# A change to a kernel

A Trainium2 kernel in Tile. Each change is traced through the code before it is run; then its result is given, and at the end why.

## The inputs

From the reference program:

~~~python
D_MODEL = 1024
BATCH = 1
SEQ = 256
DEPTH = 2
N_MEM = 256
EPS = 1e-6
CHUNK = 128
N_BRANCH = 4
S5_WIDTH = 512
S5_GROUP = 16
S5_GROUPS = S5_WIDTH // S5_GROUP
S5_STATE = 64
S5_DT_MIN = 1e-3
S5_DT_MAX = 1e-1
SSD_HEADS = 8
SSD_HEAD_DIM = 64
SSD_WIDTH = SSD_HEADS * SSD_HEAD_DIM
SSD_GROUPS = 2
SSD_HEADS_PER_GROUP = SSD_HEADS // SSD_GROUPS
SSD_STATE = 64
SSD_CONV = 4
SSD_CONV_DIM = SSD_WIDTH + 2 * SSD_GROUPS * SSD_STATE
RET_HEADS = 8
RET_HEAD_DIM = 64
RET_WIDTH = RET_HEADS * RET_HEAD_DIM
ROPE_BASE = 10000.0
LRU_WIDTH = 512
LRU_BLOCKS = 8
LRU_BLOCK = LRU_WIDTH // LRU_BLOCKS
LRU_CONV = 4
LRU_C = 8.0
SECTION_WIDTHS = (S5_WIDTH, SSD_WIDTH, SSD_CONV_DIM, SSD_HEADS,
                  RET_WIDTH, RET_WIDTH, RET_WIDTH, RET_WIDTH,
                  LRU_WIDTH, LRU_WIDTH, N_BRANCH * D_MODEL)
IN_TOTAL = sum(SECTION_WIDTHS)
BRANCH_WIDTH = 512
XA_HEADS = 4
XA_HEAD_DIM = D_MODEL // XA_HEADS
D_FF = 2816
N_EXPERTS = 8
TOP_K = 2
D_FF_EXPERT = 3584
~~~

The reference program's inputs, by name, type and shape:

~~~text
x: float32 [1, 256, 1024]
mem: float32 [1, 256, 1024]
positions: int32 [1, 256]
norm_mix: float32 [2, 1024]
w_in: float32 [2, 1024, 8968]
b_gate: float32 [2, 4096]
s5_lam_re: float32 [2, 32, 64]
s5_lam_im: float32 [2, 32, 64]
s5_b_re: float32 [2, 32, 64, 16]
s5_b_im: float32 [2, 32, 64, 16]
s5_c_re: float32 [2, 32, 16, 64]
s5_c_im: float32 [2, 32, 16, 64]
s5_d: float32 [2, 32, 16]
s5_log_dt: float32 [2, 32]
s5_w_glu: float32 [2, 512, 512]
ssd_conv_w: float32 [2, 4, 768]
ssd_conv_b: float32 [2, 768]
ssd_dt_bias: float32 [2, 8]
ssd_a_log: float32 [2, 8]
ssd_d: float32 [2, 8]
ssd_norm: float32 [2, 512]
ret_norm: float32 [2, 512]
lru_conv_w: float32 [2, 4, 512]
lru_conv_b: float32 [2, 512]
lru_wa: float32 [2, 8, 64, 64]
lru_ba: float32 [2, 512]
lru_wx: float32 [2, 8, 64, 64]
lru_bx: float32 [2, 512]
lru_lam: float32 [2, 512]
w_branch: float32 [2, 4, 512, 1024]
w_out: float32 [2, 1024, 1024]
norm_xa: float32 [2, 1024]
norm_mem: float32 [2, 1024]
xa_wq: float32 [2, 1024, 1024]
xa_wk: float32 [2, 1024, 1024]
xa_wv: float32 [2, 1024, 1024]
xa_wo: float32 [2, 1024, 1024]
norm_ffn: float32 [2, 1024]
ffn_w1: float32 [1, 1024, 2816]
ffn_w3: float32 [1, 1024, 2816]
ffn_w2: float32 [1, 2816, 1024]
moe_router: float32 [1, 1024, 8]
moe_w1: float32 [1, 8, 1024, 3584]
moe_w3: float32 [1, 8, 1024, 3584]
moe_w2: float32 [1, 8, 3584, 1024]
norm_final: float32 [1024]
~~~

## The kernel

This version passes the check below. Parts that the changes do not touch are left out, as marked.

~~~python
import math
from contextlib import ExitStack
from types import SimpleNamespace
import numpy as np
import concourse.bass as bass
import concourse.tile as tile
from concourse import mybir
F32 = mybir.dt.float32
F32R = mybir.dt.float32r
I32 = mybir.dt.int32
AF = mybir.ActivationFunctionType
ALU = mybir.AluOpType
AX = mybir.AxisListType
PSUM = bass.MemoryType.PSUM
P = 128
T = 256
D = 1024
EPS = 1e-6
NL = 2
MB = 33
SPARE = 3
MSP = 4
CAP = 19
RAW, WHI, WLO, LEAD = 6, 5, 4, 2
# ... lines 25 to 30 stand in the diff
C_SCW, C_SCB, C_LCW, C_LCB, C_BA, C_BX, C_LAM, C_SN, C_RN, C_SD, C_AL, C_DTB, C_S5D = (
    0, 24, 30, 46, 50, 54, 58, 62, 66, 70, 74, 82, 90)
NP = 106
N_MIX, N_XA, N_MEM, N_FFN, N_FIN = 0, 2, 4, 6, 8
K_ID, K_TI, K_TS, K_IO, K_SEL, NK = 0, 128, 256, 384, 512, 1536
def f(ap):
    return ap.bitcast(F32)
# ... lines 38 to 44 left out
class Parts:
    def __init__(self, nb):
        self.nb = nb
        self.hi, self.lo = {}, {}
        self.ready = [Event() for _ in range((nb + 3) // 4)]
    def h(self, k, s=slice(None)):
        return self.hi[k // 4][:, k % 4, s]
    def l(self, k, s=slice(None)):
        return self.lo[k // 4][:, k % 4, s]
    def hs(self, k, n):
        return self.hi[k // 4][:, k % 4:k % 4 + n, :]
    def ls(self, k, n):
        return self.lo[k // 4][:, k % 4:k % 4 + n, :]
# ... lines 58 to 60 left out
def together(gens):
    gens = [g for g in gens if g is not None]
    while gens:
        gens = [g for g in gens if next(g, 0) is None]
        if gens:
            yield
class Users:
    def __init__(self, jobs, tiles):
        self.left, self.tiles = len(jobs), tiles
        for j in jobs:
            j.uses.append(self)
class Job:
    def __init__(self, w, c0, n, kb, banks, mm, evac=None, need=None, start=None):
        self.w, self.c0, self.n, self.kb, self.banks = w, c0, n, kb, banks
        self.mm, self.evac, self.start = mm, evac, start
        self.need = need or (lambda k: ())
# ... lines 77 to 82 stand in the diff
class Engine:
    def __init__(self, eng, key, loom):
        self.eng, self.key, self.loom = eng, key, loom
    def __getattr__(self, name):
        fn = getattr(self.eng, name)
        def call(out, *a, **k):
            self.loom.charge(self.key, name, out, a, k)
            return fn(out, *a, **k)
        return call
SETS = {AF.Gelu_apprx_tanh: ("gelu",), AF.Sqrt: ("sqrt",), AF.Silu: ("silu",), AF.Sin: ("sin", "silu"), AF.Exp: ("exp",),
        AF.Tanh: ("exp", "gelu", "silu")}
class Loom:
    LANES = dict(norm=(0.2, 22.06), evac=(0.6, 1046.56), s5=(0.0, 3.12), q=(0.4, 3.12), a=(0.2, 2.0), b=(0.2, 3.12))
    BUSY = 5.5
    def __init__(self):
        self.clk = dict(pe=0.0, dve=0.0, act=0.0, pool=0.0, dma=0.0)
        self.lanes = {n: dict(q=[], cur=None, wait=(), ready=0.0) for n in self.LANES}
        self.now = 0.0
        self.t0 = self.end = 0.0
        self.set = self.last = None
        self.side = 4
        self.tiles = self.want = 0
        self.signals = []
        self.acc = []
    def charge(self, key, name, out, a, k):
        n = out.free_size()
        ins = [x for x in a if isinstance(x, bass.AP)]
# ... lines 110 to 115 stand in the diff
            if s and self.set not in s:
                self.set = s[0]
                c += 1.28
        elif key == "pool":
            c = 0.25 + n * (0.0022 if name == "tensor_tensor" else 0.0009 if name == "memset" else 0.0035)
        elif key == "dma":
            self.clk["dma"] = max(self.clk["dma"], self.now) + out.partition_size() * out.free_nbytes() / 360e3
            self.end = max(self.end, self.clk["dma"] + 2.0)
            return
        else:
            n = max([n] + [x.free_size() for x in ins[:1]])
            fast = name in ("tensor_scalar", "tensor_copy") and not psum
            c = 0.07 + n * (0.0063 if name == "reciprocal" else 0.00052 if fast else 0.00104) + 0.06 * psum
            if any(x.tensor.name == self.last for x in ins):
                c += 0.13
            self.last = out.tensor.name
# ... lines 132 to 134 left out
    def spawn(self, lane, gen):
        e = Event()
        self.lanes[lane]["q"].append((gen, e))
        return e
    def signal(self, e):
        self.signals.append(e)
    def stage(self, ln):
        gen, e = ln["cur"]
        self.t0 = self.end = max(ln["ready"], 0.0)
        self.signals = []
        try:
            y = next(gen)
# ... lines 147 to 152 left out
        ln["ready"], ln["wait"] = end, ()
# ... lines 154 to 159 left out
    def pump(self):
        again = True
        while again:
            again = False
            for rank, (n, (early, queue)) in enumerate(self.LANES.items()):
                ln = self.lanes[n]
                while True:
# ... lines 167 to 170 left out
                    if any(w.t is None for w in ln["wait"]):
                        break
                    if ln["wait"]:
                        ln["ready"] = max([ln["ready"]] + [w.t for w in ln["wait"]])
# ... lines 175 to 177 left out
                    if ln["ready"] > self.now + early or max(self.clk["dve"], self.clk["act"]) > self.now + queue:
                        break
                    self.stage(ln)
                    self.now = max(self.now, self.clk["pe"])
                    again = True
    def until(self, cond):
        self.pump()
        n = 0
        while not cond():
            self.now += 0.25
            self.pump()
            n += 1
            assert n < 4000, f"the order waits for itself at {self.now:.0f}: {[(x, v['cur'] and v['cur'][0].__name__, len(v['wait'])) for x, v in self.lanes.items()]}, {self.tiles} tiles, {self.side} banks"
    def wait(self, events):
        self.until(lambda: all(e.t is not None and e.t <= self.now + 0.1 for e in events))
    def banks(self, n):
        while self.side < n:
            yield
        self.side -= n
    def drain(self):
        self.until(lambda: all(v["cur"] is None and not v["q"] for v in self.lanes.values()))
class Stream:
    def __init__(self, k, items):
        self.k, self.items = k, items
        self.flat = [(j, c) for j in items if isinstance(j, Job) for c in j.chunks()]
# ... lines 203 to 216 stand in the diff
                t = k.m("rawm")
            t = t[:, :nk * j.n]
            k.loom.clk["dma"] = max(k.loom.clk["dma"], k.loom.now) + nk * j.n * 1.43e-3
            k.nc.sync.eng.dma_start(t.rearrange("p (k n) -> p k n", k=nk), src.rearrange("(k p) n -> p k n", p=P))
            self.loaded.append((t, k.loom.clk["dma"] + 2.0, own))
    def high(self):
        k, lm = self.k, self.k.loom
        t, at, _ = self.loaded[len(self.his)]
        hi = k.wh.tile([P, 1024], F32R, tag="whi", name=k.name("whi"))[:, :t.shape[1]]
        lm.t0 = lm.end = max(at, lm.now)
        k.nc.scalar.activation(hi, t, AF.Copy)
        self.his.append((hi, lm.end + 0.1))
# ... lines 229 to 235 stand in the diff
        self.his[i] = None
# ... lines 237 to 248 stand in the diff
        while len(self.ready) <= min(i + self.lead, len(self.flat) - 1):
            n = len(self.ready)
            at = self.loaded[n][1]
            if at > lm.now:
                if n > i:
                    break
                lm.until(lambda: lm.now >= at)
            self.split(n)
            self.load()
    def run(self):
        k, lm = self.k, self.k.loom
        i = 0
        for it in self.items:
            if not isinstance(it, Job):
                it()
                lm.pump()
                continue
            if it.start:
                it.start()
            it.begin.t = lm.now
            acc = None
            for k0, nk in it.chunks():
                self.ahead(i)
                lm.pump()
                if acc is None:
                    while sum(b for b, _ in lm.acc) + it.banks > 4:
                        lm.wait([lm.acc.pop(0)[1]])
                    acc = [k.acc_bank() for _ in range(it.banks)]
                hi, lo, at = self.ready[i]
# ... lines 278 to 286 stand in the diff
                if not u.left:
                    k.free(u.tiles)
            if it.evac:
                self.emit(it, acc)
            else:
                it.out.t = lm.now
    def emit(self, it, acc):
        lm = self.k.loom
        end = Event()
        end.t = lm.now + 0.2
        def gen():
            yield end
            yield from self.k.room(it.room)
            r = it.evac(acc)
            if r is not None:
                yield from r
            lm.signal(it.out)
        lm.acc.append((it.banks, lm.spawn("evac", gen())))
class Trunk:
    def __init__(self, ctx, tc, a):
        self.tc, self.a = tc, a
        self.loom = Loom()
        raw = tc.nc
        self.raw = raw
        self.nc = SimpleNamespace(**{n: Engine(getattr(raw, n), key, self.loom) for n, key in (
            ("tensor", "pe"), ("vector", "dve"), ("scalar", "act"), ("gpsimd", "pool"), ("sync", "dma"))})
        pool = lambda nm, bufs, **kw: ctx.enter_context(tc.tile_pool(name=nm, bufs=bufs, **kw))
        self.cst = pool("cst", 1)
        self.sm = pool("sm", 2)
        self.accp, self.sidep = pool("acc", 4, space=PSUM), pool("side", 4, space=PSUM)
        self.mp = pool("m", MB)
        self.wr, self.wh, self.wl = pool("wr", RAW), pool("wh", WHI), pool("wl", WLO)
        self.n = 0
        self.has = {n: Event() for n in ("decay", "rope", "bias", "s5")}
    def name(self, s):
        self.n += 1
        return f"{s}_{self.n}"
    def acc_bank(self):
        return self.accp.tile([P, 512], F32, tag="acc", name=self.name("acc"))
    def bank(self):
        yield from self.loom.banks(1)
        return self.sidep.tile([P, 512], F32, tag="side", name=self.name("ps"))
    def warm(self, n):
        ps = yield from self.bank()
        for _ in range(n):
            self.nc.tensor.matmul(ps[:, :P], self.ident, self.ident, start=True, stop=True)
        self.drop()
    def two_banks(self):
        yield from self.loom.banks(2)
        return [self.sidep.tile([P, 512], F32, tag="side", name=self.name("ps")) for _ in range(2)]
    def drop(self, n=1):
        self.loom.side += n
    def m(self, what, dt=F32):
        self.loom.tiles += 1
        assert self.loom.tiles <= MB, f"no tile is left for {what} at {self.loom.now:.0f}"
        return self.mp.tile([P, 1024], dt, tag="m", name=self.name(what))
    def free(self, n=1):
        self.loom.tiles -= n
    def room(self, n):
        self.loom.want += n
        while self.loom.tiles + n > MB:
            yield
        self.loom.want -= n
    def m4(self, what, dt=F32):
        return self.m(what, dt).rearrange("p (b t) -> p b t", b=4)
    def alloc(self, x, i, what):
        x.hi[i], x.lo[i] = self.m4(what + "h", F32R), self.m4(what + "l", F32R)
    def small(self, n, tag, dt=F32, bufs=None):
        return self.sm.tile([P, n], dt, tag=tag, name=self.name(tag), **({"bufs": bufs} if bufs else {}))
# ... lines 356 to 376 left out
        self.scr, self.used = self.m("scr"), 0
# ... lines 378 to 407 left out
        for _ in range(3):
# ... lines 409 to 482 left out
    def sincos(self, out, x, n, eng):
# ... lines 484 to 491 left out
        x2 = x[:, None, :].to_broadcast([P, 2, n])
        eng.tensor_scalar(r, k, -c1, None, op0=ALU.mult)
        eng.tensor_tensor(v(r), v(r), x2, op=ALU.add)
# ... lines 495 to 523 left out
    def derive_s5(self):
# ... lines 525 to 527 left out
        self.used = 0
        v = lambda t: t.rearrange("p (l n) -> p l n", l=NL)
        g = lambda nm: c.tile([P, n2], F32, name=nm)
        step, th, mag, lrs = (self.scratch(n2) for _ in range(4))
        lr, li = (v(self.lam[:, i * n2:i * n2 + n2]) for i in range(2))
        yield from self.exp_acc(step, self.lam[:, 2 * n2:], n2, eng)
        eng.tensor_tensor(v(lrs), lr, v(step), op=ALU.mult)
        eng.tensor_tensor(v(th), li, v(step), op=ALU.mult)
# ... lines 536 to 584 left out
        self.used = 0
# ... lines 586 to 599 left out
        ct, st = self.rope = [c.tile([P, 2, 64], F32, name=f"rope{i}") for i in range(2)]
# ... lines 601 to 604 left out
    def split(self, hi, lo, src, scale=None):
        nc = self.nc
        if scale is None:
            nc.scalar.activation(hi, src, AF.Copy)
            yield
            nc.vector.tensor_tensor(lo, src, f(hi), op=ALU.subtract)
        else:
            nc.scalar.activation(hi, src, AF.Copy, scale=scale)
            yield
            nc.vector.scalar_tensor_tensor(lo, src, scale, f(hi), op0=ALU.mult, op1=ALU.subtract)
    def mm3(self, out, xh, xl, wh, wl, start, stop):
        mm = self.nc.tensor.matmul
        mm(out, xh, wh, start=start, stop=False)
        mm(out, xh, wl, start=False, stop=False)
        mm(out, xl, wh, start=False, stop=stop)
    def lin_tm(self, w, n0, n1, x, kb, ev, extra=None, after=(), free=0):
        jobs = []
        for nb, c0 in enumerate(range(n0, n1, 512)):
            n = min(512, n1 - c0)
            def mm(acc, k, wh, wl, nb=nb, n=n):
                for t in range(2):
                    s = slice(t * P, t * P + P)
                    self.mm3(acc[t][:, :n], x.h(k, s), x.l(k, s), wh, wl, k == 0, k == kb - 1 and extra is None)
                    if k == kb - 1 and extra is not None:
                        extra(nb, acc[t][:, :n])
# ... lines 630 to 636 left out
    def lin_fm(self, w, n0, n1, x, kb, ev, free=0):
        jobs = []
        for c0 in range(n0, n1, 512):
            n = min(512, n1 - c0)
            bs = (n + P - 1) // P
            def mm(acc, k, wh, wl, n=n, bs=bs):
                for b in range(bs):
                    m = min(P, n - b * P)
                    o = slice(b * P, b * P + m)
                    out = acc[b // 2][:m, b % 2 * T:b % 2 * T + T]
                    for i, (ww, xx) in enumerate(((wh, x.h(k)), (wh, x.l(k)), (wl, x.h(k)))):
                        self.nc.tensor.matmul(out, ww[:, o], xx, start=(k == 0 and b % 2 == 0 and i == 0),
                                              stop=(k == kb - 1 and i == 2), skip_group_check=True)
# ... lines 650 to 657 left out
    def norm(self, wi, src, events, x, keep=None):
# ... lines 659 to 686 left out
    def to_fm(self, n, x, nb=8, scale=None, b0=0, what="x"):
# ... lines 688 to 707 left out
    def s5_tables(self, l):
# ... lines 709 to 724 left out
        while k < 64:
# ... lines 726 to 728 left out
            if 2 * k < 64:
                nk = [self.small(16, f"ek{i}")[:, :, None] for i in range(2)]
# ... lines 731 to 735 left out
    def s5_ops(self, l, q):
# ... lines 737 to 740 left out
        B = z1[:, 0:256].rearrange("p (i b h) -> p i b h", i=4, b=4)
# ... lines 742 to 783 left out
        C0 = tc_[:, 512:768].rearrange("p (i b h) -> p i b h", i=2, b=4)
# ... lines 785 to 805 left out
        ps = (yield from self.bank()).rearrange("p (b n) -> p b n", b=4)
# ... lines 807 to 824 left out
    def s5(self, l, U, ready, ys):
        ops, tb = [None] * 4, []
        built, done = [Event() for _ in range(4)], [Event() for _ in range(4)]
# ... lines 828 to 848 left out
    def s5_quarter(self, l, q, tb, ops, U, ys):
# ... lines 850 to 873 left out
        a_, b_ = slice(0, 63), slice(1, 64)
# ... lines 875 to 893 left out
    def s5_in(self, U):
        nc = self.nc
        def ev(b0, ps, n):
            if not U:
                U.append(self.m("s5u").rearrange("p (a c) -> p a c", a=16))
            Uv = U[0].rearrange("p (q b) c -> p q b c", b=4)
            for q in range(4):
                for j in range(4):
                    src = ps[32 * q:32 * q + 32, :, j::4]
                    dst = Uv[32 * (3 - j):32 * (3 - j) + 32, q, b0:b0 + 2, :]
                    nc.scalar.copy(dst, src)
        return ev
    def s5_glu(self, l, ys, yout):
# ... lines 907 to 915 left out
        def ev(b0, ps, n):
            if not b0:
                self.alloc(yout, 0, "y5")
            tg = self.m("s5tg")[:, 0:512].rearrange("p (b t) -> p b t", b=2)
            nc.scalar.activation(tg, ps, AF.Tanh, scale=0.5)
            yield
            nc.vector.scalar_tensor_tensor(tg, tg, 1.0, ys[0][:, b0:b0 + 2, :], op0=ALU.add, op1=ALU.mult)
            yield from self.split(yout.hs(b0, 2), yout.ls(b0, 2), tg, scale=0.5)
            self.free()
            if b0:
                self.free()
                self.loom.signal(yout.ready[0])
# ... lines 928 to 1006 left out
    def ssd(self, l, w_in, x, yout):
        nc = self.nc
        mm = nc.tensor.matmul
        s = {}
        def ev(b0, ps, n):
            if b0 == 6:
                df = self.m("dtf")[:8, :T]
                nc.vector.tensor_copy(df, ps[:8, 0, :])
                yield
                for t in range(2):
                    nc.tensor.transpose(ps[:, 1, 8 * t:8 * t + 8], df[:, t * P:t * P + P], self.ident[:8, :8])
                self.free()
                yield
                s["dt"] = self.small(16, "ddt", bufs=1)
                nc.vector.tensor_copy(s["dt"], ps[:, 1, :16])
                return
            if b0 == 0:
                s["x"] = self.m4("ds")
            if b0 == 4:
                s["bc"] = self.m("dbc").rearrange("p (b t) -> p b t", b=4)
            xc = s["x"][:, b0:b0 + 2, :] if b0 < 4 else s["bc"][:, 0:2, :]
            yield from self.conv(xc, ps, b0, l, C_SCW, C_SCB)
            yield
            if b0 < 4:
                th = self.m("dth")[:, 0:512].rearrange("p (b t) -> p b t", b=2)
            else:
                th = s["bc"][:, 2:4, :]
            nc.scalar.activation(th, xc, AF.Tanh, scale=0.5)
            yield
            nc.vector.scalar_tensor_tensor(xc, th, 1.0, xc, op0=ALU.add, op1=ALU.mult)
            if b0 < 4:
                self.free()
# ... lines 1039 to 1105 left out
        def task():
# ... lines 1107 to 1125 left out
            for b0 in range(0, 4, 2):
                py = (yield from self.bank()).rearrange("p (b t) -> p b t", b=2)
                for b in range(2):
                    for i in range(2):
# ... lines 1130 to 1132 left out
                        kw = dict(skip_group_check=True)
# ... lines 1134 to 1150 left out
            for t in range(2):
                for b in range(4):
                    mm(pq[:, t:t + 1], zt[:, b, t * P:t * P + P], self.ones, start=(b == 0), stop=(b == 3))
            self.free()
            yield from self.room(2)
            self.alloc(yout, 0, "yd")
            for b in range(4):
                yield from self.split(yout.h(b), yout.l(b), y[:, b, :], scale=self.hn[:, l, b:b + 1])
# ... lines 1159 to 1161 left out
            self.drop()
            self.rs = self.small(2, "drs")
            self.rsqrt2(self.rs, ss)
            self.loom.signal(yout.ready[0])
        return jx, jz, task
    def ret(self, l, w_in, x, yout):
        nc = self.nc
        mm = nc.tensor.matmul
        hv = lambda ap: ap.rearrange("p (h e) -> p h e", h=8)
        s = {}
        def evr(w):
            def ev(nb, t, ps, n):
                ct, st = self.rope
                if not t:
                    s["a" + w] = self.m(f"ra{w}").rearrange("p (t n) -> p t n", t=2)
                A = s["a" + w][:, t, :]
                src = hv(ps)
                B = self.m("rb")[:, 0:512]
                nc.vector.tensor_tensor(hv(A), src, ct[:, t, None, :].to_broadcast([P, 8, 64]), op=ALU.mult)
                for hf in range(2):
# ... lines 1182 to 1188 stand in the diff
            if not t:
                s["v"] = self.m("rv").rearrange("p (t n) -> p t n", t=2)
            nc.scalar.copy(s["v"][:, t, :], ps)
        def evg(nb, t, ps, n):
            if not t:
                s["g"] = self.m("rsg").rearrange("p (t n) -> p t n", t=2)
            sg = s["g"][:, t, :]
# ... lines 1196 to 1201 left out
        def to_heads(w):
            A = s["a" + w]
            yield from self.room(1)
            fm = s[w] = self.m4(f"rf{w}")
            for b0 in range(0, 4, 2):
                ps = (yield from self.bank()).rearrange("p (b t) -> p b t", b=2)
                for b in range(2):
                    for t in range(2):
                        nc.tensor.transpose(ps[:, b, t * P:t * P + P], A[:, t, (b0 + b) * P:(b0 + b) * P + P],
                                            self.ident)
                yield
                nc.scalar.copy(fm[:, b0:b0 + 2, :], ps)
                self.drop()
            self.free()
            yield
        def scores():
            yield from self.room(5)
            dtab = [self.m4("rdt") for _ in range(2)]
# ... lines 1220 to 1304 left out
    def gate(self, l, br, x, w_in):
# ... lines 1306 to 1310 left out
        def ev(nb, t, ps, n):
            if t not in tg:
                tg[t] = self.m("tg")
            nc.scalar.activation(tg[t][:, nb * 512:nb * 512 + 512], ps, AF.Tanh, scale=0.5)
        c0 = SEC["gate"] + br * D
        return tg, self.lin_tm(w_in, c0, c0 + D, x, 8, ev, extra=bias, after=(self.has["bias"],))
    def branch(self, l, br, y, tg, merged, first):
        nc = self.nc
        done = []
        def ev(nb, t, ps, n):
            if t not in merged:
                merged[t] = self.m("merged")
            o = slice(nb * 512, nb * 512 + 512)
            g, m = tg[t][:, o], merged[t][:, o]
            one = br == first[nb] and br != 1
            nc.vector.scalar_tensor_tensor(m if one else g, g, 1.0, ps, op0=ALU.add, op1=ALU.mult)
            if one:
                pass
            elif br == first[nb]:
                nc.vector.tensor_scalar(m, g, self.rs[:, t:t + 1], None, op0=ALU.mult)
            elif br != 1:
                nc.vector.tensor_tensor(m, m, g, op=ALU.add)
            else:
                nc.vector.scalar_tensor_tensor(m, g, self.rs[:, t:t + 1], m, op0=ALU.mult, op1=ALU.add)
            done.append(t)
            if len(done) == 4:
                self.free(2)
# ... lines 1338 to 1340 left out
        self.nc.vector.tensor_tensor(h, h, ps, op=ALU.add)
    def mixing(self, l, events, order):
        a, lm = self.a, self.loom
        w_in = a["w_in"][l]
        x = Parts(8)
        yl, yd, yr, y5 = (Parts(4) for _ in range(4))
# ... lines 1347 to 1355 left out
        first = [min(range(4), key=lambda br: order.index(f"{l}b{br}{h}")) for h in "ab"]
# ... lines 1357 to 1365 left out
        jobs = dict(x=jx, gl=jgl, bc=jb[:1], dt=jb[1:], u=ju, q=jq, k=jk, z=jz, v=jv, g=jg)
# ... lines 1367 to 1376 left out
        jobs.update(glu=glu, outa=out[:1], outb=out[1:], norm=spawn("norm", self.norm(N_MIX + l, self.h_tiles(), events, x)),
                    lru=spawn("a", lru()), ssd=spawn("b", ssd()), ret=spawn("a", ret()), build=spawn("s5", build),
                    run=spawn("q", run) + spawn("q", glu_task()), merge=spawn("norm", merge()))
        return {f"{l}{n}": j for n, j in jobs.items()}, [j.out for j in out]
    def mem_jobs(self, l):
        nc = self.nc
        x = [Parts(8), Parts(8)] if l else [Parts(8)] * 2
        kk, vv = {}, {}
# ... lines 1385 to 1406 left out
    def cross(self, l, events, jk, jv, k, v):
        nc, a, lm = self.nc, self.a, self.loom
        mm = nc.tensor.matmul
# ... lines 1410 to 1476 left out
        jobs = dict(xq0=jq[:1], xq1=jq[1:], xo0=wo[:1], xo1=wo[1:], xa=[lambda: lm.spawn("a", task())],
                    xnorm=[lambda: lm.spawn("norm", self.norm(N_XA + l, self.h_tiles(), events, x))])
        return {f"{l}{n}": j for n, j in jobs.items()}, [j.out for j in wo]
    def ffn(self, l, x):
        nc, a, lm = self.nc, self.a, self.loom
        w1, w3, w2 = (a[f"ffn_w{i}"][0] for i in (1, 3, 2))
        hid = Parts(FF // P)
        items, jobs = [], []
        for c0 in range(0, FF, 512):
            w = min(512, FF - c0)
            s = {}
            def ev1(nb, t, ps, n, s=s):
                if not t:
                    s["h"] = self.m("ht").rearrange("p (t n) -> p t n", t=2)
                nc.scalar.activation(s["h"][:, t, :n], ps, AF.Silu)
            def ev3(nb, t, ps, n, s=s):
                ht = s["h"][:, t, :n]
                nc.vector.tensor_tensor(ht, ht, ps, op=ALU.mult)
# ... lines 1495 to 1505 left out
    def moe(self, l, events):
        nc, a, lm = self.nc, self.a, self.loom
        mm = nc.tensor.matmul
        st = SimpleNamespace()
        x = Parts(8)
        st.routed, st.weighted, st.scaled, st.placed = (Event() for _ in range(4))
        st.parts = Event(), Event()
# ... lines 1513 to 1553 left out
        def ev(acc):
            lf = self.m("lf")
            nc.scalar.copy(lf[:NE, :T], acc[0][:NE, 0:T])
            yield
            for t in range(2):
                nc.tensor.transpose(acc[0][:, T + t * NE:T + t * NE + NE], lf[:NE, t * P:t * P + P], self.ident[:NE, :NE])
            self.free()
            yield from self.warm(W3)
            yield
            st.lg = self.small(2 * NE, "lg", bufs=1)
            nc.vector.tensor_copy(st.lg, acc[0][:, T:T + 2 * NE])
        job = Job(a["moe_router"], 0, NE, 8, 1, logits, ev, need=lambda k: (x.ready[k // 4],))
        job.room = 1
        Users([job], 4)
        def route():
# ... lines 1569 to 1572 left out
            sel, comb, slot = (mp.tile([P, 2, NE], F32, name=n) for n in ("sel2", "comb", "slot"))
# ... lines 1574 to 1604 left out
            nc.vector.tensor_tensor(comb, comb, mx[:, :, None].to_broadcast([P, 2, NE]), op=ALU.mult)
            lm.signal(st.weighted)
            yield 20.0
            ps = yield from self.bank()
            nc.tensor.transpose(ps[:2 * NE, 0:P], slot.rearrange("p t e -> p (t e)"), self.ident)
            yield
            m1, m2 = self.small(1, "m1", bufs=1), self.small(1, "m2", bufs=1)
            nc.vector.tensor_reduce(m1[:2 * NE], ps[:2 * NE, 0:P], axis=AX.X, op=ALU.max)
            yield
            nc.tensor.transpose(ps[:1, P:P + 2 * NE], m1[:2 * NE], self.ident[:2 * NE, :2 * NE])
            yield
            st.most = mp.tile([P, 1], I32, name="most")
            nc.vector.tensor_reduce(m2[:1], ps[:1, P:P + 2 * NE], axis=AX.X, op=ALU.max)
            nc.vector.tensor_copy(st.most[:1], m2[:1])
            self.drop()
# ... lines 1620 to 1624 left out
        return keep(), [before], [after, job], st
    def experts(self, st):
        nc, a, lm = self.nc, self.a, self.loom
        mm = nc.tensor.matmul
        nb = FE // 512
        b_ = SimpleNamespace()
        gathered = [[Event(), Event()] for _ in range(NE)]
# ... lines 1632 to 1644 stand in the diff
        def gather(es):
# ... lines 1646 to 1652 stand in the diff
            for t in range(2):
                for i, e in enumerate(es):
                    nc.vector.tensor_scalar(G[:, i, t, :], self.iota, st.slot[:, t, e:e + 1], None, op0=ALU.is_equal)
            lm.signal(st.placed)
            yield
# ... lines 1658 to 1675 stand in the diff
            for i, e in enumerate(es):
                ps = yield from self.bank()
                for t in range(2):
                    nc.tensor.transpose(ps[:, t * P:t * P + P], f(G[:, i, t, :]), self.ident)
                yield
                nc.scalar.copy(b_.G[:, e % 4, :], ps[:, 0:T])
                self.drop()
# ... lines 1683 to 1742 stand in the diff
        late = []
        for e in range(NE):
# ... lines 1745 to 1765 stand in the diff
            s.cap = 1
        s.run()
        self.loom.drain()
    def final(self, done):
        nc, h = self.nc, self.h_tiles()
        yield from self.room(3)
        w, n = self.m("nw"), [self.m(f"n{t}") for t in range(2)]
        nc.sync.dma_start(w, self.a["norms"][N_FIN:N_FIN + 1, :].partition_broadcast(P))
        ss, sc, rs = self.small(4, "e_ss", bufs=1), self.small(2, "n_ss"), self.small(2, "n_rs")
        a, b = slice(0, 512), slice(512, D)
        yield done[0]
# ... lines 1777 to 1781 left out
        yield done[1]
# ... lines 1783 to 1787 left out
        nc.vector.tensor_scalar(sc, sc, 2.0 ** 26 / D, EPS * 2.0 ** 26, op0=ALU.mult, op1=ALU.add)
# ... lines 1789 to 1799 left out
def trunk(tc, a):
    with ExitStack() as ctx:
        k = Trunk(ctx, tc, a)
        lm = k.loom
# ... lines 1804 to 1808 left out
        ready = ()
        for l in range(NL):
            task, jk, jv, kk, vv = k.mem_jobs(l)
# ... lines 1812 to 1819 left out
            more, ready = k.mixing(l, ready, order)
            steps.update(more)
            more, ready = k.cross(l, ready, jk, jv, kk, vv)
# ... lines 1823 to 1827 left out
        task, pre, job, st = k.moe(NL - 1, ready)
# ... lines 1829 to 1831 left out
        k.stream([j for s in items + [pre, last, job] for j in s] + k.experts(st))
# ... lines 1833 to 1848 left out
def layout(inp):
# ... lines 1850 to 1867 left out
    put(C_SD, fm(np.repeat(g["ssd_d"], 64, axis=1)))
    put(C_AL, np.broadcast_to(g["ssd_a_log"][:, None, :], (NL, P, 8)))
    put(C_DTB, np.broadcast_to(g["ssd_dt_bias"][:, None, :], (NL, P, 8)))
    def pairs(v):
        return v.reshape(NL, 4, 4, 2, 64).transpose(0, 3, 4, 2, 1).reshape(NL, P, 16)
    lam = [pairs(v) for v in (g["s5_lam_re"], g["s5_lam_im"], np.repeat(g["s5_log_dt"][:, :, None], 64, axis=2))]
    z[:, :32, C_S5D:C_S5D + 16] = g["s5_d"].reshape(NL, 4, 4, 2, 16).transpose(0, 3, 4, 2, 1).reshape(NL, 32, 16)
    s5 = []
    for nm in ("s5_b_re", "s5_b_im", "s5_c_re", "s5_c_im"):
        w = g[nm] if "_b_" in nm else g[nm].transpose(0, 1, 3, 2)
        s5.append(w.reshape(NL, 4, 4, 2, 64, 16).transpose(0, 3, 4, 2, 1, 5).reshape(NL, P, 4, 4, 16))
    lw = np.zeros((NL, 2, 64, 2, 4, 2, 64), np.float32)
    for i, nm in enumerate(("lru_wa", "lru_wx")):
        w = g[nm].reshape(NL, 4, 2, 64, 64).transpose(0, 2, 3, 1, 4)
# ... lines 1882 to 1884 left out
    pos = g["positions"].reshape(2, P).transpose(1, 0)
    return {
        "x": g["x"].reshape(T, D), "mem": g["mem"].reshape(T, D), "pos": np.ascontiguousarray(pos),
        "norms": np.concatenate([g["norm_mix"], g["norm_xa"], g["norm_mem"], g["norm_ffn"],
                                 g["norm_final"][None, :]], axis=0),
        "pp": z, "lam": np.stack(lam, axis=1).transpose(2, 1, 0, 3).reshape(P, -1), "s5bc": np.stack(s5, axis=3), "lruw": lw.reshape(NL, P, 2, 4, P),
        "kst": kst, "decay": decay, "freq": freq,
# ... lines 1892 to 1899 stand in the diff
    from concourse.bass_utils import run_bass_kernel_spmd
    nc = bacc.Bacc("TRN2", target_bir_lowering=False, num_devices=1)
    arrays = layout(inputs)
    a = {k: nc.dram_tensor(k, v.shape, mybir.dt.from_np(v.dtype), kind="ExternalInput").ap()
         for k, v in arrays.items()}
    a["out"] = nc.dram_tensor("out_0_dram", (T, D), F32, kind="ExternalOutput").ap()
# ... lines 1906 to 1908 left out
    return r.results[0]["out_0_dram"].reshape(1, T, D)
~~~

## The check

Each version is built for the chip and then run in the instruction-level simulator with its race detector on. The run must end, and the outputs must be finite and agree with the reference within bounds. A version can fail by a data race, a semaphore race, a deadlock, NaN or inf, wrong values, a read of memory that it has not written, or a refusal by the build. The simulator fills memory that was never written with NaN and refuses most reads of bytes that still belong to an earlier tile. Tile gives a tile its slot at its first write; tiles of one tag take their slots in the order in which the code first writes them, while other ready work may be reordered; a deadlock over slots is found when the kernel is built. The race detector takes semaphore waits and drains, with what follows from them, as order. Queue order serves between TensorE's matmuls and transposes, except in the row-tile case below; on another engine it does not order a compute instruction's write after an earlier compute instruction's read, whatever the distance. It also counts as data races, when nothing orders them, two engines on one PSUM bank and 32-partition quadrant, reads included; two matmuls from different row tiles of one tiling mode into one bank and quadrant; and two Pool instructions in which different Q7 cores both read or both write the same 16 partitions, the cores being counted from each operand's start partition. A wait on an engine's compute instruction covers its earlier compute instructions. Most reads of SBUF or PSUM bytes last written under another tensor's name are refused, padding included.

## Change 1, to the kernel above

~~~diff
--- before.py
+++ after.py
@@ -25,6 +25,7 @@
 FF = 2816
 FE = 3584
 NE = 8
+CP, C0 = 96, 64
 AHEAD = 1
 W1, W2, W3, W4 = 8, 4, 9, 4
 SEC = dict(u=0, z=512, xbc=1024, dt=1792, q=1800, k=2312, v=2824, g=3336, xl=3848, gl=4360, gate=4872)
@@ -77,6 +78,7 @@
         self.begin, self.out = Event(), Event()
         self.step = 1024 // n
         self.room = 0
+        self.raw = False
         self.uses = []
     def chunks(self):
         return [(k, min(self.step, self.kb - k)) for k in range(0, self.kb, self.step)]
@@ -110,6 +112,9 @@
         psum = any(str(x.space) == bass.MemoryType.PSUM for x in ins)
         if key == "pe":
             c = max(n, 16) * (1 if ins[0].dtype == F32R else 2 if name == "transpose" else 4) / 2400
+            m = ins[0].free_size()
+            if name != "transpose" and ins[0].dtype == F32 and n >= T and m in (32, 64) and ins[0].partition_size() == P:
+                c *= m / P * 1.03
         elif key == "act":
             s = SETS.get(a[1] if len(a) > 1 else None)
             c = 0.24 + n * 0.00047 if psum else 0.09 + n * 0.00084
@@ -203,14 +208,20 @@
         self.loaded, self.his, self.ready = [], [], []
         self.lead = LEAD
         self.cap = 0
+        self.used = dict(raw=0, whi=0, wlo=0)
+        self.parted = sum(not j.raw for j, _ in self.flat)
     def load(self):
         k = self.k
         while len(self.loaded) < len(self.flat):
             j, (k0, nk) = self.flat[len(self.loaded)]
             src = j.w[k0 * P:(k0 + nk) * P, j.c0:j.c0 + j.n]
-            own = sum(o for *_, o in self.loaded[len(self.ready):]) < RAW
+            pools = dict(raw=(k.wr, RAW))
+            if j.raw and len(self.ready) >= self.parted:
+                pools.update(whi=(k.wh, WHI), wlo=(k.wl, WLO))
+            own = next((n for n, (_, bufs) in pools.items() if self.used[n] < bufs), None)
             if own:
-                t = k.wr.tile([P, 1024], F32, tag="raw", name=k.name("raw"))
+                t = pools[own][0].tile([P, 1024], F32, tag=own, name=k.name("raw"))
+                self.used[own] += 1
             elif k.loom.tiles + k.loom.want >= self.cap:
                 break
             else:
@@ -229,7 +240,11 @@
     def split(self, i):
         k, lm = self.k, self.k.loom
         j, (k0, nk) = self.flat[i]
-        t, _, own = self.loaded[i]
+        t, at, own = self.loaded[i]
+        if j.raw:
+            self.his.append(None)
+            self.ready.append((t.rearrange("p (k n) -> p k n", k=nk), None, at))
+            return
         while len(self.his) <= i:
             self.high()
         hi, at = self.his[i]
@@ -237,12 +252,16 @@
         lo = k.wl.tile([P, 1024], F32R, tag="wlo", name=k.name("wlo"))[:, :nk * j.n]
         lm.t0 = lm.end = at
         k.nc.vector.tensor_tensor(lo, t, f(hi), op=ALU.subtract)
-        if not own:
-            k.free()
+        self.drop(own)
         v = lambda x: x.rearrange("p (k n) -> p k n", k=nk)
         self.ready.append((v(hi), v(lo), lm.end + 0.2))
-        if len(self.his) == i + 1 < len(self.loaded) and self.loaded[i + 1][1] <= lm.now:
+        if len(self.his) == i + 1 < min(len(self.loaded), self.parted) and self.loaded[i + 1][1] <= lm.now:
             self.high()
+    def drop(self, own):
+        if own:
+            self.used[own] -= 1
+        else:
+            self.k.free()
     def ahead(self, i):
         lm = self.k.loom
         self.load()
@@ -278,9 +297,11 @@
                 for kk in range(nk):
                     lm.wait(it.need(k0 + kk))
                     lm.t0 = lm.end = max(lm.now, at)
-                    it.mm(acc, k0 + kk, hi[:, kk, :], lo[:, kk, :])
+                    it.mm(acc, k0 + kk, hi[:, kk, :], None if it.raw else lo[:, kk, :])
                     lm.now = max(lm.now, lm.clk["pe"])
                 self.ready[i] = None
+                if it.raw:
+                    self.drop(self.loaded[i][2])
                 i += 1
             for u in it.uses:
                 u.left -= 1
@@ -1182,7 +1203,7 @@
                     o, i_ = slice(32 * hf, 32 * hf + 32), slice(32 - 32 * hf, 64 - 32 * hf)
                     nc.vector.tensor_tensor(hv(B)[:, :, o], src[:, :, i_],
                                             st[:, t, None, o].to_broadcast([P, 8, 32]), op=ALU.mult)
-                nc.gpsimd.tensor_tensor(A, A, B, op=ALU.add)
+                nc.vector.tensor_tensor(A, A, B, op=ALU.add)
                 self.free()
             return ev
         def evv(nb, t, ps, n):
@@ -1632,13 +1653,12 @@
         done = [Event(), Event()]
         turns = [(0,), (1,), (2, 3), (4, 5), (6, 7)]
         def places(e):
-            b_.xg.append([self.m(f"xg{e}{i}", F32R).rearrange("p (d s) -> p d s", d=8) for i in range(2)])
+            b_.xg.append(self.m(f"xg{e}").rearrange("p (d s) -> p d s", d=8))
         def buffers():
-            lm.until(lambda: lm.tiles + 6 <= MB)
-            h2 = lambda what, dt=F32R: [v for t in (self.m(what, dt),) for v in (t[:, 0:512], t[:, 512:1024])]
+            lm.until(lambda: lm.tiles + 4 <= MB)
+            h2 = lambda what: [v for t in (self.m(what),) for v in (t[:, 0:512], t[:, 512:1024])]
             b_.xg, b_.y = [], []
-            b_.h = [[v.rearrange("p (j s) -> p j s", j=4) for v in h2(f"eh{j}")] for j in range(2)]
-            b_.t = h2("eht", F32)
+            b_.h, b_.t = h2("eh"), h2("eht")
             places(0)
             b_.G = self.m("eg", F32R).rearrange("p (e n) -> p e n", e=4)
             self.cur.cap = MB
@@ -1646,7 +1666,7 @@
             n = len(es)
             for e in es:
                 if len(b_.xg) == e < 3:
-                    yield from self.room(2)
+                    yield from self.room(1)
                     places(e)
             i0 = es[0] % 4
             G = b_.G[:, i0:i0 + n, :].rearrange("p i (t s) -> p i t s", t=2)
@@ -1658,18 +1678,19 @@
             self.cur.lead = LEAD
             step = 4 // n
             for h in range(0, 8, 4):
-                for j, src in enumerate((st.nh, st.nl)):
-                    yield st.parts[j]
-                    for d0 in range(h, h + 4, step):
-                        ps = (yield from self.bank()).rearrange("p (d i s) -> p d i s", d=step, i=n)
+                for d0 in range(h, h + 4, step):
+                    ps = (yield from self.bank())[:, :4 * CP].rearrange("p (d i s) -> p d i s", d=step, i=n)
+                    for j, src in enumerate((st.nh, st.nl)):
+                        yield st.parts[j]
                         for d in range(step):
                             o = slice((d0 + d) * P, (d0 + d) * P + P)
                             for t in range(2):
-                                mm(ps[:, d], src[t][:, o], G[:, :, t, :], start=(t == 0), stop=(t == 1))
-                        yield
-                        for i, e in enumerate(es):
-                            nc.scalar.copy(b_.xg[e % 3][j][:, d0:d0 + step, :], ps[:, :, i, :])
-                        self.drop()
+                                mm(ps[:, d], src[t][:, o], G[:, :, t, :CP], start=(d == j == t == 0),
+                                   stop=(j == 1 and t == 1), skip_group_check=True)
+                    yield
+                    for i, e in enumerate(es):
+                        nc.scalar.copy(b_.xg[e % 3][:, d0:d0 + step, :CP], ps[:, :, i, :])
+                    self.drop()
                 for e in es:
                     lm.signal(gathered[e][h // 4])
             yield
@@ -1683,60 +1704,90 @@
         def scatter(e, py, halves, done=None):
             S = b_.G[:, e % 4, :]
             if not b_.y:
-                yield from self.room(2)
-                b_.y += [self.m(f"ey{i}", F32R) for i in range(2)]
+                yield from self.room(3)
+                b_.y += [self.m("ey"), self.m("eyh", F32R), self.m("eyl", F32R)]
+                nc.gpsimd.memset(b_.y[0][CP:], 0.0)
+            y, yh, yl = b_.y
             yield st.weighted
             for c in halves:
-                o = slice(c * 512, c * 512 + 512)
-                yield from self.split(b_.y[0][:, o], b_.y[1][:, o], py[c])
-                self.drop()
+                nc.scalar.copy(y[:C0, c * 512:c * 512 + 512], py[0][c * C0:c * C0 + C0, :])
+                for q in range(2 * c, 2 * c + 2):
+                    nc.scalar.copy(y[C0:CP, q * 256:q * 256 + 256], py[1][q * 32:q * 32 + 32, 0:256])
+            o = slice(halves[0] * 512, halves[-1] * 512 + 512)
+            if halves[-1]:
+                self.drop(2)
+            yield
+            nc.scalar.copy(yh[:, o], y[:, o])
+            yield
+            nc.vector.tensor_tensor(yl[:, o], y[:, o], f(yh)[:, o], op=ALU.subtract)
             yield
             for t in range(2):
                 for c in halves:
                     o = slice(c * 512, c * 512 + 512)
                     ps = yield from self.bank()
-                    mm(ps, S[:, t * P:t * P + P], b_.y[0][:, o], start=True, stop=False)
-                    mm(ps, S[:, t * P:t * P + P], b_.y[1][:, o], start=False, stop=True)
+                    mm(ps, S[:, t * P:t * P + P], yh[:, o], start=True, stop=False)
+                    mm(ps, S[:, t * P:t * P + P], yl[:, o], start=False, stop=True)
                     yield
                     hc = self.h[:, t, o]
                     nc.vector.scalar_tensor_tensor(hc, ps, st.comb[:, t, e:e + 1], hc, op0=ALU.mult, op1=ALU.add)
                     self.drop()
             if done:
                 lm.signal(done)
+        def product(o2, o4, first, last, x2, x4, w2, w4, halves=(0, 1)):
+            kw = dict(start=first, stop=last, skip_group_check=True)
+            for c in halves:
+                mm(o2(c), x2, w2(c), **kw)
+            for q in range(2 * halves[0], 2 * halves[-1] + 2):
+                mm(o4(q), x4, w4(q), **kw)
         def up(e, b):
             i = (e * nb + b) % 2
             t = lambda: b_.t[i]
-            def mm1(acc, k, wh, wl):
+            def mm1(acc, k, w, _):
                 x = b_.xg[e % 3]
-                self.mm3(acc[0], x[0][:, k, :], x[1][:, k, :], wh, wl, k == 0, k == 7)
-            def ev1(acc):
-                nc.scalar.activation(t(), acc[0], AF.Silu)
-            def ev3(acc):
-                nc.vector.tensor_tensor(t(), t(), acc[0], op=ALU.mult)
+                w = w.rearrange("p (w n) -> p w n", w=2)
+                product(lambda c: acc[0][c * C0:c * C0 + C0, :].rearrange("p (w n) -> p w n", w=2),
+                        lambda q: acc[1][q * 32:q * 32 + 32, 0:256].rearrange("p (w n) -> p w n", w=2),
+                        k == 0, k == 7, x[:, k, :C0], x[:, k, C0:CP],
+                        lambda c: w[:, :, c * 256:c * 256 + 256], lambda q: w[:, :, q * P:q * P + P])
+            def ev(acc):
+                nc.scalar.activation(t()[:, 0:256], acc[0][:, 0:256], AF.Silu)
+                nc.scalar.activation(t()[:, 256:384], acc[1][:, 0:128], AF.Silu)
+                yield
+                nc.vector.tensor_tensor(t()[:, 0:256], t()[:, 0:256], acc[0][:, 256:512], op=ALU.mult)
+                nc.vector.tensor_tensor(t()[:, 256:384], t()[:, 256:384], acc[1][:, 128:256], op=ALU.mult)
                 yield
                 pt = yield from self.bank()
-                for j in range(4):
+                for j in range(3):
                     nc.tensor.transpose(pt[:, j * P:j * P + P], t()[:, j * P:j * P + P], self.ident)
                 yield
-                hh, hl = b_.h[i]
-                yield from self.split(hh, hl, pt.rearrange("p (j s) -> p j s", j=4))
+                nc.vector.tensor_copy(b_.h[i][:, :384], pt[:, :384])
                 self.drop()
             need = lambda k: (gathered[e][k // 4],)
-            return [Job(a["moe_w1"][e], b * 512, 512, 8, 1, mm1, ev1, need),
-                    Job(a["moe_w3"][e], b * 512, 512, 8, 1, mm1, ev3, need)]
+            j = Job(a["moe_w13"][e, b], 0, 1024, 8, 2, mm1, ev, need)
+            j.raw = True
+            return j
         def down(e, b, done, py):
-            jobs = []
-            for c in range(2):
-                def start():
-                    if not py:
-                        lm.until(lambda: lm.side >= 2)
-                        lm.side -= 2
-                        py.extend(self.sidep.tile([P, 512], F32, tag="side", name=self.name("py")) for _ in range(2))
-                def mmd(acc, k, wh, wl, c=c):
-                    hh, hl = b_.h[(e * nb + b) % 2]
-                    self.mm3(py[c], hh[:, k, :], hl[:, k, :], wh, wl, b == 0 and k == 0, b == nb - 1 and k == 3)
-                jobs.append(Job(a["moe_w2"][e, b * 512:b * 512 + 512], c * 512, 512, 4, 0, mmd,
-                                need=lambda k: (done,), start=start))
+            def start():
+                if not py:
+                    lm.until(lambda: lm.side >= 2)
+                    lm.side -= 2
+                    py.extend(self.sidep.tile([P, 512], F32, tag="side", name=self.name("py")) for _ in range(2))
+            def mmd(acc, k, w, _, c=None):
+                x = b_.h[(e * nb + b) % 2]
+                o2, o4 = k % 2 * P + k // 2 * C0, 256 + k * 32
+                c0 = (c or 0) * 512
+                product(lambda c: py[0][c * C0:c * C0 + C0, :], lambda q: py[1][q * 32:q * 32 + 32, 0:256],
+                        b == 0 and k == 0, b == nb - 1 and k == 3, x[:, o2:o2 + C0], x[:, o4:o4 + 32],
+                        lambda c: w[:, c * 512 - c0:c * 512 - c0 + 512],
+                        lambda q: w[:, q * 256 - c0:q * 256 - c0 + 256], (0, 1) if c is None else (c,))
+            w = a["moe_w2"][e, b * 512:b * 512 + 512]
+            kw = dict(need=lambda k: (done,), start=start)
+            if e < NE - 1 or b < nb - 1:
+                jobs = [Job(w, 0, 1024, 4, 0, mmd, **kw)]
+            else:
+                jobs = [Job(w, c * 512, 512, 4, 0, lambda *x, c=c: mmd(*x, c=c), **kw) for c in range(2)]
+            for j in jobs:
+                j.raw = True
             return jobs
         first = turns.pop(0)
         items = [buffers, lambda: lm.spawn("b", wait_for(st.routed, gather(first)))]
@@ -1745,21 +1796,22 @@
             py = []
             for b in range(nb):
                 ups = up(e, b)
-                items += ups + late
-                late = down(e, b, ups[1].out, py)
+                items += [ups] + late
+                late = down(e, b, ups.out, py)
                 if b == nb - 3 and turns and turns[0][0] == e + 1:
                     items.append(lambda es=turns.pop(0): lm.spawn("b", gather(es)))
             if e < NE - 1:
                 late.append(lambda e=e, py=py: lm.spawn("b", scatter(e, py, (0, 1))))
         half = [lambda c=c: lm.spawn("b", scatter(e, py, (c,), done[c])) for c in range(2)]
         return items + [lambda: lm.spawn("norm", self.final(done)), late[0], half[0], late[1], half[1],
-                        lambda: self.free(12)]
+                        lambda: self.free(9)]
     def overflow(self, st):
         nc, raw = self.nc, self.raw
         last = raw.values_load(st.most[0:1, 0:1], min_val=0, max_val=T)
-        with self.tc.If(last > P):
-            nc.vector.tensor_scalar(st.slot, st.slot, float(P), None, op0=ALU.subtract)
-            self.stream(self.experts(st), more=True)
+        for n in (CP, 2 * CP):
+            with self.tc.If(last > n):
+                nc.vector.tensor_scalar(st.slot, st.slot, float(CP), None, op0=ALU.subtract)
+                self.stream(self.experts(st), more=True)
     def stream(self, items, more=False):
         s = self.cur = Stream(self, items)
         if more:
@@ -1892,8 +1944,9 @@
         "before": np.tril(np.ones((NE, NE), np.float32), -1)[None],
         **{n: g[n] for n in ("w_in", "b_gate", "s5_w_glu", "w_branch", "w_out", "xa_wq", "xa_wk", "xa_wv", "xa_wo",
                              "ffn_w1", "ffn_w3", "ffn_w2")},
-        "moe_router": g["moe_router"][0], "moe_w1": g["moe_w1"][0], "moe_w3": g["moe_w3"][0],
-        "moe_w2": g["moe_w2"][0],
+        "moe_router": g["moe_router"][0], "moe_w2": g["moe_w2"][0],
+        "moe_w13": np.stack([g[n][0].reshape(NE, D, FE // 512, 512).swapaxes(1, 2) for n in ("moe_w1", "moe_w3")], 3)
+        .reshape(NE, FE // 512, D, 1024),
     }
 def kernel(**inputs):
     import concourse.bacc as bacc
~~~

### Trace

1. Hunks in order.
- `CP, C0 = 96, 64`: expert capacity 96, split 64 + 32.
- `Job.raw`, `charge`: a flag and the cost model.
- `Stream.__init__`, `load`: counters `used`, `parted`; raw jobs may load F32 tiles under tags "raw", "whi", "wlo".
- `split`, `drop`, `run`: raw jobs skip hi/lo; the slot count falls after the chunk's matmuls.
- `evr`: the rope add moves from `gpsimd` to `vector`.
- `places`, `buffers`, `gather`: one F32 `xg` tile per expert; hi and lo accumulate in one side bank; width `:CP`.
- `scatter`: three tiles `ey`, `eyh`, `eyl`; a GpSimd memset on `[CP:]`.
- `product`, `up`, `down`: fp32 column-tiled matmuls, two `acc` banks, `py[0]`, `py[1]`.
- Item list, `free(9)`, `overflow` twice, `moe_w13` layout.

2. Stream slots. `parted` counts non-raw chunks, which precede the expert jobs in `flat`. `high()` is bounded by `min(len(self.loaded), self.parted)`, so `his` gets `None` at the right index. "whi"/"wlo" are lent once `len(self.ready) >= self.parted`. Can a lent slot wait on a reader behind it? The hi and lo tiles of the last parted chunks are read by matmuls of earlier chunks, which need no later load. The router job's `x` comes from a norm whose lines are left out. `used` falls only after the chunk's matmuls are traced. All tiles are 4 KiB, so pool sizes stay.

3. Rope add. `tensor_tensor(A, A, B)` has both SBUF inputs at partition 0; dependencies are Tile's. Legal on VectorE.

4. Gather matmuls. For n=1: step=4, `ps` is [128, 4, 1, 96]; for n=2: step=2, [128, 2, 2, 96]; both 384 columns in one bank. `start=(d == j == t == 0)` is true only for the first matmul. The Trainium skill, "PSUM — Partial Sum Buffer", states that the first flag clears the bank's bits on the written quadrants, and later groups on disjoint columns overwrite where bits are clear. d=0,j=0,t=0 clears all four quadrants; d=1..3 at t=0 overwrite; t=1 and j=1 add. The sum is hi plus lo, in fp32. The moving operand `G[:, :, t, :CP]` is F32R with inner run 96. `xg[..., :CP]` is written by the copy; `mm1` reads `:C0` and `C0:CP` only, so columns 96..127 are never read.

5. Up product. `w` is [128, 2, 512] (w1, w3), matching `np.stack(..., 3)`: [e, b, D, 2, 512]. c=0 writes `acc[0]` partitions 0..63, c=1 partitions 64..127, 512 columns each: [w1 256 | w3 256]. q=0..3 write `acc[1]` partitions 32q..32q+31, 256 columns. Each carries `start=True` at k=0. Does a second start clear the first's bits? The zero region covers only the written quadrants, and these are disjoint. Both input operands start at partition 0 with K=128, so there is one row tile only. `ev` reads `acc[0][:, 0:512]` and `acc[1][:, 0:256]`, all written.

6. Hidden layout. `t[c*64+s, n]` holds feature c*256+n. Transpose j=0,1 gives `h[n', j*128 + c*64 + s]` = feature c*256+j*128+n'. For w2 rows k*128: j=k%2, c=k//2, offset `k % 2 * P + k // 2 * C0`: k=0→0, 1→128, 2→64, 3→192. This agrees with `o2`. j=2 gives `h[n, 256+q*32+s]` = feature q*128+n, so `o4 = 256 + k*32` agrees. Only `[:, :384]` of each half is written and read.

7. Down product. `py[0]` partitions c*64.. take output columns c*512..; `py[1]` partitions q*32.. take q*256... For the last two jobs, c=0 gives q=0,1 and c=1 gives `c0=512`, q=2,3, slices 0:256 and 256:512. There b=6, so no start; accumulation continues from b=0.

8. Last expert's bank sharing. `scatter(7, py, (0,))` reads `py[0][0:64]`, `py[1][0:64]` on ScalarE while `late[1]` writes partitions 64..127 of the same banks on TensorE. Different quadrants, and Tile orders two engines on one bank within a tensor anyway. `drop(2)` happens once, on `halves[-1] == 1`.

9. Scatter copies. `y[:64]` from `py[0][64:128]` shifts partitions by 64; `y[64:96]` from `py[1][32q:32q+32]` is a 32-partition quadrant move. The passing `s5_in` holds the 32-partition form; for 64 from 64 to 0 both starts are quadrant-aligned, and the Trainium skill does not say more. Rows 96..127 of `y` come from `memset(b_.y[0][CP:], 0.0)`, a single Pool instruction, under the name `ey`. Rows 96..127 of S meet zeros in `yh`, `yl`, so tokens past capacity add nothing until the overflow pass, where `slot - 96` falls in 1..96. Three passes cover 288 ≥ 256 tokens. `last` is loaded once; the tests `> 96`, `> 192` fit.

10. Tile count. Old: `xg` 6, h 2, t 1, G 1, y 2 = 12. New: 3 + 1 + 1 + 1 + 3 = 9, equal to `free(9)`. `buffers` takes 4, equal to `tiles + 4`.

11. First-write order under tag "m". In `buffers`, `eh`, `eht`, `xg0`, `eg` are created, but first written later: `eg` in gather, then `xg0`, `eht`, `eh`. Slots come at first write in code order, and the count never exceeds MB since creation is counted early. A raw "rawm" tile is now held until its matmuls, and `free()` follows them in code order. A later tile that needs that slot waits on matmuls traced earlier, so no cycle forms from this.

12. Side banks. `py` holds 2 of 4 through an expert; gather, `ev` and scatter each take one at a time. In gather the bank is now held across `yield st.parts[1]`. The first gather runs before any `py` exists, and the lines that signal `st.parts` are left out. `acc`: 2 banks per up job, bounded by `sum(...) + it.banks > 4`; `ev` of job b+1 needs a side bank: 2 held by `py`, at e>0 possibly 2 more by the next `py`. Scatter releases the old pair after plain copies, needing only `room(3)` once and `st.weighted`. `cap = MB` lets loads fill tiles, but `tiles + want >= cap` stops them, and `drop` frees as chunks run. In `run`, `start()` is called before the job's chunks while loaded-ahead rawm tiles are held; for e=1 the scatter of e=0 was spawned seven-plus chunks earlier, at the up job between, whose 8 chunks free tiles. `room(3)` is met.

13. `b_.t[i]`, `b_.h[i]` reuse: `ev` of block b+2 is traced after `down(b)`, since `late` follows `ups(b+1)`. Tile orders the write after those reads. ScalarE Silu and VectorE multiply on one `acc` bank are the same tensor, serialized by bank.

14. Weighing. Indices, flags and counts agree; plain fp32 matmuls lose no precision. The riskiest new access is the fp32 column-tiled `product` with a start per partition range in one bank, closed by `acc[1][q * 32:q * 32 + 32, 0:256]`, one quadrant per group. Next is the read of `y[96:128]`, closed by the memset. Remaining exposure lies with build rules on column tile 96 and the mixed-dtype tags, which the printed lines do not break. The forecast is a pass.

Verdict before the run: it passes the check (chance of passing: 66 in 100).

### Result

The version deadlocked.

~~~text
DeadlockException: Deadlock detected!
Tile raw_1753_10641 (needed by I-10642, InstDMACopy from kernel.py::231) is waiting for a slot of tag 'whi' of pool 'wh' (bufs=5); all of that tag's slots are held by raw_1749_10633, raw_1750_10635, raw_1751_10637, raw_1752_10639, whi_1743_10611.
If the tiles on a line above must be live at the same time, raise bufs= for their tag or give some of them another tag.
  line 1959, in kernel: with tile.TileContext(nc) as tc:
~~~

## Trying a fix

The message says that the DMA into `raw_1753` needs a fifth slot of 'whi', while four lent tiles, `raw_1749` to `raw_1752`, and one hi tile, `whi_1743`, hold all five. `load` lends while `self.used["whi"] < WHI`, but `high` never adds to that count, nor does `split` for 'wlo'. Once the last parted chunk is in `ready`, `load` may therefore lend five slots, although `run` has yet to write that chunk's matmuls, the readers of its hi and lo. The DMA so precedes the release it needs; likely that chunk's input in turn needs later work on the sync queue. The change's `pools.update(...)` line set this off. Counting every hi and lo tile until its matmuls are traced cures both pools and keeps the lending.

~~~diff
--- before.py
+++ after.py
@@ -235,4 +235,5 @@
         t, at, _ = self.loaded[len(self.his)]
         hi = k.wh.tile([P, 1024], F32R, tag="whi", name=k.name("whi"))[:, :t.shape[1]]
+        self.used["whi"] += 1
         lm.t0 = lm.end = max(at, lm.now)
         k.nc.scalar.activation(hi, t, AF.Copy)
@@ -251,4 +252,5 @@
         self.his[i] = None
         lo = k.wl.tile([P, 1024], F32R, tag="wlo", name=k.name("wlo"))[:, :nk * j.n]
+        self.used["wlo"] += 1
         lm.t0 = lm.end = at
         k.nc.vector.tensor_tensor(lo, t, f(hi), op=ALU.subtract)
@@ -303,4 +305,7 @@
                 if it.raw:
                     self.drop(self.loaded[i][2])
+                else:
+                    self.used["whi"] -= 1
+                    self.used["wlo"] -= 1
                 i += 1
             for u in it.uses:
~~~

With hi and lo tiles counted, a slot of 'whi' or 'wlo' is lent only after its former tile's last matmul is traced, so the DMA waits on earlier work alone. The six 'raw' slots still cover the chunks that `ahead` may need. The order of later loads shifts, and the tile count of `rawm` may shift with it. A fault in the new expert products or the overflow passes could have been hidden, since the build stopped first. Chance of passing: 72 in 100.

The patched version passed the check.

The run confirms that the patched version builds and passes the check; it was not run on a chip. The patch cures the fault and keeps the lending, giving up only the loan of slots still in use. The 'wlo' count was not tested alone. "needs a fifth slot" is false: `raw_1753` is the fifth loan, and with the hi tile it is a sixth tile for five slots. Why the matmuls that read `whi_1743` could not run first rests on left-out lines; the sync queue's part is a guess. The test on `self.parted` was another place to mend.

## Why change 1 failed

The rule comes from the check: a tile gets its slot at its first write, tiles of one tag are first written in code order, and a deadlock over slots is found at the build. A slot may thus be lent safely once the last reader of its former tile stands earlier in the code; the writing of that former tile is not enough. A reader that stands later, on another engine, closes a deadlock only where it in turn needs work that waits on the blocked write.

The passing kernel never loaded into "whi" or "wlo". Only `high()` and `split` took those slots, paced by `lead`.

On a chip. The build stops while the instructions are being ordered, so no program exists and nothing reaches a chip.

The trace in hindsight. Step 2 asked the right question, "Can a lent slot wait on a reader behind it?", and closed it with "read by matmuls of earlier chunks, which need no later load". It took earlier in `flat` to mean earlier in code order, and it never counted the slots. It could not show those matmuls free of the blocked load, so the suspicion should have stayed open as a deadlock risk.

"`used` falls only after the chunk's matmuls are traced" holds for raw jobs only; `split` drops it for parted chunks. Step 14's "counts agree" is false for "whi" and "wlo". Its "Remaining exposure lies with build rules on column tile 96 and the mixed-dtype tags" is false too, since it leaves out the slots of the lent tags. The trace named no second fault, and the run of the patched version showed none.

To carry over. When a change lends a pool tag to a second kind of tile, add the loans to the tiles of the first kind still live at that point in code order and compare the sum with `bufs`. Check that the condition opening the loan follows the last traced reader of the old tiles, not their writer, or else that no reader still to come needs work that waits on the loan.
